# A change to a kernel

A Trainium2 kernel in Tile. Each change is traced through the code before it is run; then its result is given, and at the end why.

## The inputs

From the reference program:

~~~python
D_MODEL = 1024
BATCH = 1
SEQ = 512
DEPTH = 2
GRID_W = 64
CTX_LEN = 256
N_MIXERS = 2
N_LAYERS_NA = (DEPTH + N_MIXERS - 1) // N_MIXERS
N_LAYERS_LRU = DEPTH // N_MIXERS
N_SUBLAYERS = 3
N_MOD = 3 * N_SUBLAYERS
FFN_HIDDEN = 256 * ((8 * D_MODEL // 3 + 255) // 256)
NA_HEADS = 16
NA_HEAD_DIM = D_MODEL // NA_HEADS
NA_WIN_ROWS = 8
NA_WIN_COLS = 16
ROPE_BASE = 10000.0
ROPE_PAIRS_PER_AXIS = NA_HEAD_DIM // 4
LRU_WIDTH = 5 * D_MODEL // 4
LRU_BLOCKS = 10
LRU_BLOCK_W = LRU_WIDTH // LRU_BLOCKS
LRU_C = 8.0
CONV_W = 4
CONV_PAD_LEFT = 2
CONV_PAD_RIGHT = CONV_W - 1 - CONV_PAD_LEFT
RMS_EPS = 1e-6
FFN_RES_WEIGHT = 0.5
kernel_name = 'hybrid_natten_rglru_macaron_dit'
_drawn_inputs = setup_inputs
def setup_inputs(seed: int = 0) -> dict:
    key = jax.random.key(seed)
    ks = jax.random.split(key, 24)
    f32 = jnp.float32
    def nrm(k, shape, scale):
        return jax.random.normal(k, shape, f32) * scale
    a_pow = jax.random.uniform(ks[21], (N_LAYERS_LRU, 2, LRU_WIDTH), f32, 0.9, 0.999)
    s = a_pow ** (1.0 / LRU_C)
    return {
        'x': nrm(ks[0], (BATCH, SEQ, D_MODEL), 1.0),
        'c': nrm(ks[1], (BATCH, D_MODEL), 1.0),
        'ctx': nrm(ks[2], (BATCH, CTX_LEN, D_MODEL), 1.0),
        'c_ctx': nrm(ks[3], (D_MODEL,), 1.0),
        'ada_w': nrm(ks[4], (DEPTH, D_MODEL, N_MOD * D_MODEL), D_MODEL ** -0.5),
        'ada_b': nrm(ks[5], (DEPTH, N_MOD * D_MODEL), 0.01),
        'norm_pre': 1.0 + nrm(ks[6], (DEPTH, N_SUBLAYERS, D_MODEL), 0.05),
        'norm_post': 1.0 + nrm(ks[7], (DEPTH, N_SUBLAYERS, D_MODEL), 0.05),
        'ffn_w_gate': nrm(ks[8], (DEPTH, 2, D_MODEL, FFN_HIDDEN), D_MODEL ** -0.5),
        'ffn_w_up': nrm(ks[9], (DEPTH, 2, D_MODEL, FFN_HIDDEN), D_MODEL ** -0.5),
        'ffn_w_down': nrm(ks[10], (DEPTH, 2, FFN_HIDDEN, D_MODEL), FFN_HIDDEN ** -0.5),
        'na_w_qkv': nrm(ks[11], (N_LAYERS_NA, D_MODEL, 3 * D_MODEL), D_MODEL ** -0.5),
        'na_w_o': nrm(ks[12], (N_LAYERS_NA, D_MODEL, D_MODEL), D_MODEL ** -0.5),
        'na_rpb': nrm(ks[13], (N_LAYERS_NA, NA_HEADS, 2 * NA_WIN_ROWS - 1, 2 * NA_WIN_COLS - 1), 0.1),
        'lru_w_in': nrm(ks[14], (N_LAYERS_LRU, D_MODEL, 2 * LRU_WIDTH), D_MODEL ** -0.5),
        'lru_conv_w': nrm(ks[15], (N_LAYERS_LRU, CONV_W, LRU_WIDTH), CONV_W ** -0.5),
        'lru_conv_b': nrm(ks[16], (N_LAYERS_LRU, LRU_WIDTH), 0.01),
        'lru_w_a': nrm(ks[17], (N_LAYERS_LRU, 2, LRU_BLOCKS, LRU_BLOCK_W, LRU_BLOCK_W), LRU_BLOCK_W ** -0.5),
        'lru_b_a': nrm(ks[18], (N_LAYERS_LRU, 2, LRU_WIDTH), 0.01),
        'lru_w_x': nrm(ks[19], (N_LAYERS_LRU, 2, LRU_BLOCKS, LRU_BLOCK_W, LRU_BLOCK_W), LRU_BLOCK_W ** -0.5),
        'lru_b_x': nrm(ks[20], (N_LAYERS_LRU, 2, LRU_WIDTH), 0.01),
        'lru_lambda': jnp.log(s) - jnp.log1p(-s),
        'lru_w_o': nrm(ks[22], (N_LAYERS_LRU, LRU_WIDTH, D_MODEL), LRU_WIDTH ** -0.5),
    }
def setup_inputs(seed=0):
    import zlib
    import numpy as np
    out = dict(_drawn_inputs(seed))
    spreads = {}
    factors = {'na_rpb': 4.676, 'lru_conv_b': 8.0, 'lru_b_a': 64.0, 'lru_b_x': 46.347}
    for name, (base, spread) in spreads.items():
        noise = np.random.default_rng([zlib.crc32(name.encode()), seed]).standard_normal(out[name].shape)
        drawn = base * np.exp(spread * noise) if base else spread * noise
        out[name] = jnp.asarray(drawn.astype(out[name].dtype))
    for name, factor in factors.items():
        out[name] = (out[name] * factor).astype(out[name].dtype)
    return out
~~~

## The kernel

This version passes the check below. Parts that the changes do not touch are left out, as marked.

~~~python
import numpy as np
import concourse.bass as bass
import concourse.tile as tile
from concourse import mybir
from contextlib import ExitStack
F32 = mybir.dt.float32
F32R = mybir.dt.float32r
AF = mybir.ActivationFunctionType
ALU = mybir.AluOpType
PSUM = bass.MemoryType.PSUM
D = 1024
KT = 8
S, SC = 512, 256
NTOK = S + SC
FH = 2816
LW = 1280
NH, HD = 16, 64
NEG = -1.0e30
ROUNDS = [[(0, 0), (0, 1)], [(0, 3), (0, 4)], [(0, 2), (0, 5)], [(0, 6), (0, 7)], [(0, 8), (1, 2)],
          [(1, 0), (1, 1)], [(1, 3), (1, 4)], [(1, 5), (1, 8)], [(1, 6), (1, 7)]]
WHERE = {m: (r, 2 * j) for r, ms in enumerate(ROUNDS) for j, m in enumerate(ms)}
class Net:
    def __init__(self, tc, a, out, stop=None):
        self.tc, self.nc, self.a, self.out, self.stop = tc, tc.nc, a, out, stop
    def ps(self, name):
        return self.psum.tile([128, 512], F32, name=name, tag="ps")
    def raw(self):
        return self.rawp.tile([128, 2048], F32, name="raw", tag="raw")
    def split(self, raw):
        nc = self.nc
        w = self.wp.tile([128, 2, 1024], F32R, name="w", tag="w")
        nc.scalar.copy(w[:, 0], raw)
        nc.vector.tensor_sub(w[:, 1], raw, w[:, 0].bitcast(F32))
        return w
    def load_w(self, src, shape):
        raw = self.raw()
        n = int(np.prod(shape))
        self.nc.sync.dma_start(raw[:, :n].rearrange("p (a b) -> p a b", a=shape[0]), src)
        return [self.split(raw[:, i:i + 1024]) for i in range(0, n, 1024)]
    def mm3(self, ps, l, r, first, last):
        t = self.nc.tensor
        t.matmul(ps, l[0], r[0], start=first, stop=False)
        t.matmul(ps, l[0], r[1], start=False, stop=False)
        t.matmul(ps, l[1], r[0], start=False, stop=last)
    def round_to(self, hi, lo, src, eng_hi="scalar"):
        nc = self.nc
        if eng_hi == "scalar":
            nc.scalar.copy(hi, src)
        elif eng_hi == "vector":
            nc.vector.tensor_copy(hi, src)
        else:
            nc.gpsimd.tensor_scalar(hi, src, 1.0, None, op0=ALU.mult)
        nc.vector.tensor_sub(lo, src, hi.bitcast(F32))
    def ada_round(self, r):
        nc, a = self.nc, self.a
        ps = self.ps("ada")
        for kt in range(KT):
            raw = self.raw()
            for j, (i, m) in enumerate(ROUNDS[r]):
                nc.sync.dma_start(raw[:, j * 1024:(j + 1) * 1024],
                                  a["ada_w"][i, kt * 128:(kt + 1) * 128, m * 1024:(m + 1) * 1024])
            for j in range(4):
                nc.tensor.matmul(ps[32 * j:32 * j + 32], self.ccol[:, kt], raw[:, j * 512:(j + 1) * 512],
                                 start=kt == 0, stop=kt == KT - 1)
        bb = self.adap.tile([128, 512], F32, name="bb", tag="bb")
        nc.sync.dma_start(bb, a["ada_rows"][r])
        gg = self.adap.tile([128, 512], F32, name="gg", tag="gg")
        nc.sync.dma_start(gg, a["gain_rows"][r])
        nc.vector.scalar_tensor_tensor(bb, ps, self.mod_c[:, r:r + 1], bb, op0=ALU.add, op1=ALU.add)
        nc.vector.scalar_tensor_tensor(gg, bb, self.mod_c[:, 9 + r:10 + r], gg, op0=ALU.mult, op1=ALU.mult)
        nc.sync.dma_start(self.mod[r], gg)
    def mod_row(self, pool, i, m, ctx, name):
        r, j = WHERE[i, m]
        t = pool.tile([128, 2, 512], F32, name=name, tag="pab", bufs=4)
        ap = self.mod[r]
        self.nc.sync.dma_start(t, bass.AP(tensor=ap.tensor, offset=ap.offset + (32 * j + ctx) * 512,
                                          ap=[[0, 128], [32 * 512, 2], [1, 512]]))
        return t.rearrange("p a b -> p (a b)")
    def rstd(self, pool, src):
        nc = self.nc
        junk = pool.tile([128, 1024], F32, name="junk", tag="junk", bufs=1)
        ms = pool.tile([128, 1], F32, name="ms", tag="ms", bufs=6)
        nc.scalar.activation(junk, src, AF.Square, scale=1.0 / 32.0, accum_out=ms)
        nc.gpsimd.tensor_scalar(ms, ms, 1e-6, None, op0=ALU.add)
        nc.gpsimd.tensor_tensor(ms, ms, self.mhalf, op=ALU.pow)
        return ms
    def mods(self, pool, res, nrm, ctx):
        return (self.mod_row(pool, res[0], 3 * res[1] + 2, ctx, "P") if res else None,
                self.mod_row(pool, nrm[0], 3 * nrm[1] + 1, ctx, "A") if nrm else None,
                self.mod_row(pool, nrm[0], 3 * nrm[1], ctx, "B") if nrm else None)
    def boundary(self, pool, res, nrm, toks, hT=None):
        nc = self.nc
        held = None
        for t in toks:
            ctx = int(t >= 4)
            if held != ctx:
                P, A, B = self.mods(pool, res, nrm, ctx)
                held = ctx
            x = pool.tile([128, 1024], F32, name="x", tag="x", bufs=3)
            if t in self.x_saved:
                nc.sync.dma_start(x, self.xs[t * 128:(t + 1) * 128])
            elif ctx:
                nc.sync.dma_start(x, self.a["ctx"][0, (t - 4) * 128:(t - 3) * 128])
            else:
                src = self.a["x"][0].rearrange("(r g c) d -> g r c d", g=4, c=16)[t]
                for r in range(8):
                    nc.sync.dma_start(x[r * 16:(r + 1) * 16], src[r])
            if res:
                y = self.Y[t]
                rs = self.rstd(pool, y)
                nc.vector.scalar_tensor_tensor(y, y, rs, P, op0=ALU.mult, op1=ALU.mult)
                nc.gpsimd.tensor_add(x, x, y)
                if nrm is None:
                    dst = self.out[0].rearrange("(r g c) d -> g r c d", g=4, c=16)[t]
                    for r in range(8):
                        nc.sync.dma_start(dst[r], x[r * 16:(r + 1) * 16])
                else:
                    nc.sync.dma_start(self.xs[t * 128:(t + 1) * 128], x)
                    self.x_saved.add(t)
            if nrm:
                rs = self.rstd(pool, x)
                n = pool.tile([128, 1024], F32, name="n", tag="n", bufs=2)
                nc.vector.scalar_tensor_tensor(n, x, rs, A, op0=ALU.mult, op1=ALU.mult)
                nc.gpsimd.tensor_add(n, n, B)
                for q in range(2):
                    p = self.ps("nt")
                    for k in range(4):
                        nc.tensor.transpose(p[:, k * 128:(k + 1) * 128],
                                            n[:, (4 * q + k) * 128:(4 * q + k + 1) * 128], self.ident)
                    hs = hT[:, :, 4 * q:4 * q + 4, t * 128:(t + 1) * 128]
                    self.round_to(hs[:, 0], hs[:, 1], p.rearrange("p (k n) -> p k n", k=4))
    def new_hT(self):
        return self.hp.tile([128, 2, KT, NTOK], F32R, name="hT", tag="hT")
    def new_Y(self):
        return [self.yp.tile([128, 1024], F32, name=f"y{t}", tag=f"y{t}") for t in range(6)]
    def down(self, lhs, wd, toks, first):
        nc = self.nc
        for t in toks:
            for h in range(2):
                ps = self.ps("dn")
                for c in range(2):
                    l = lhs(c, t)
                    self.mm3(ps, l, [wd[c][:, q, h * 512:(h + 1) * 512] for q in range(2)], c == 0, c == 1)
                y = self.Y[t][:, h * 512:(h + 1) * 512]
                if first:
                    nc.scalar.copy(y, ps)
                else:
                    nc.vector.tensor_add(y, ps, y)
    def up_proj(self, wts, hT, o, n, c):
        ps = self.ps("up")
        for kt in range(KT):
            w = wts[kt // 4].rearrange("p q (k n) -> p q k n", k=4)[:, :, kt % 4, c * 128:(c + 1) * 128]
            self.mm3(ps[:, :n], [w[:, 0], w[:, 1]], [hT[:, 0, kt, o:o + n], hT[:, 1, kt, o:o + n]],
                     kt == 0, kt == KT - 1)
        return ps[:, :n]
    def ffn(self, i, s, hT, halves, fill, after):
        nc, a = self.nc, self.a
        f = s // 2
        n = 128 * len(halves[0])
        self.Y = self.new_Y()
        pool = self.fp
        wg, wu, wd = a["ffn_w_gate"][i, f], a["ffn_w_up"][i, f], a["ffn_w_down"][i, f]
        NP = FH // 256
        ht, dw = {}, {}
        def gate_up(p, j, g, u):
            st = {}
            for c in range(2):
                ps = self.up_proj(g, hT, j * n, n, c)
                st[c] = pool.tile([128, n], F32, name="s", tag="s", bufs=3 * 384 // n)
                nc.scalar.activation(st[c], ps, AF.Silu)
            for c in range(2):
                ps = self.up_proj(u, hT, j * n, n, c)
                h32 = pool.tile([128, n], F32, name="h32", tag="h32", bufs=3)
                nc.vector.tensor_mul(h32, ps, st[c])
                h = ht[p, c, j] = pool.tile([128, 2, n], F32R, name="h", tag="h", bufs=6)
                self.round_to(h[:, 0], h[:, 1], h32)
        def dn(p, j):
            t0 = halves[j][0]
            self.down(lambda c, t: [ht[p, c, j][:, q, (t - t0) * 128:(t - t0 + 1) * 128] for q in range(2)],
                      dw[p], halves[j], p == 0)
        for p in range(NP):
            cols = slice(p * 256, (p + 1) * 256)
            g = self.load_w(wg[:, cols].rearrange("(k p) n -> p k n", p=128), (8, 256))
            u = self.load_w(wu[:, cols].rearrange("(k p) n -> p k n", p=128), (8, 256))
            gate_up(p, 0, g, u)
            if p:
                dn(p - 1, 1)
            dw[p] = self.load_w(wd[cols].rearrange("(k p) n -> p k n", p=128), (2, 1024))
            if p in (0, NP - 1):
                dn(p, 0)
            if p == NP - 1:
                after(0)
            gate_up(p, 1, g, u)
            if p not in (0, NP - 1):
                dn(p, 0)
            for r in fill.get(p, ()):
                self.ada_round(r)
        dn(NP - 1, 1)
        after(1)
    def rows_gemm(self, hT, w, cols, groups, evac):
        wts = [t for half in range(2) for t in
               self.load_w(w[half * 512:(half + 1) * 512, cols].rearrange("(k p) n -> p k n", p=128), (4, 512))]
        for toks in groups:
            ps = {}
            for k2 in range(4):
                for t in toks:
                    if k2 == 0:
                        ps[t] = self.ps("rg")
                    for k in range(2):
                        kt = k2 * 2 + k
                        self.mm3(ps[t], [hT[:, q, kt, t * 128:(t + 1) * 128] for q in range(2)],
                                 [wts[k2][:, q, k * 512:(k + 1) * 512] for q in range(2)], kt == 0, kt == KT - 1)
            for t in toks:
                evac(t, ps[t])
    def qkv(self, hT, pool, QT, KTt, V):
        nc, a = self.nc, self.a
        rope = pool.tile([128, 4, 2, 2, HD], F32, name="rope")
        nc.sync.dma_start(rope, a["rope"])
        for hb in range(2):
            for kind, dst in enumerate((QT, KTt, None)):
                def evac(t, ps, kind=kind, dst=dst, hb=hb):
                    if kind == 2:
                        nc.scalar.copy(V[t][:, hb * 512:(hb + 1) * 512], ps)
                        return
                    t1 = pool.tile([128, 512], F32, name="t1", tag="t1", bufs=3)
                    if t < 4:
                        t2 = pool.tile([128, 512], F32, name="t2", tag="t2", bufs=2)
                        cs = rope[:, t, kind, 0][:, None, :].to_broadcast([128, 8, HD])
                        sn = rope[:, t, kind, 1].rearrange("p (s d) -> p s d", s=2)
                        sn = sn[:, None].to_broadcast([128, 8, 2, HD // 2])
                        nc.vector.tensor_mul(t1.rearrange("p (h d) -> p h d", h=8),
                                             ps.rearrange("p (h d) -> p h d", h=8), cs)
                        v4 = ps.rearrange("p (h s d) -> p h s d", h=8, s=2)
                        nc.vector.tensor_mul(t2.rearrange("p (h s d) -> p h s d", h=8, s=2), v4[:, :, ::-1, :], sn)
                        nc.gpsimd.tensor_add(t1, t1, t2)
                    else:
                        nc.scalar.activation(t1, ps, AF.Copy, scale=0.125 if kind == 0 else 1.0)
                    p = self.ps("qt")
                    for k in range(4):
                        nc.tensor.transpose(p[:, k * 128:(k + 1) * 128], t1[:, k * 128:(k + 1) * 128], self.ident)
                    nc.scalar.copy(dst[:, 4 * hb:4 * hb + 4, t * 128:(t + 1) * 128],
                                   p.rearrange("p (k n) -> p k n", k=4))
                self.rows_gemm(hT, a["na_w_qkv"][0], slice(kind * 1024 + hb * 512, kind * 1024 + (hb + 1) * 512),
                               ((0, 1, 2), (3, 4, 5)), evac)
    def attention(self, pool, psum, QT, KTt, V, OT):
        nc, a = self.nc, self.a
        mask = pool.tile([128, 7, 128], F32, name="mask")
        nc.sync.dma_start(mask, a["na_mask"])
        bias = {}
        def load_bias(hp):
            for h in range(2):
                raw = pool.tile([128, 8, 48], F32, name="rpb", tag="rpb", bufs=2)
                src = a["rpb"]
                for r in range(8):
                    nc.sync.dma_start(raw[r * 16:(r + 1) * 16],
                                      bass.AP(tensor=src.tensor, offset=src.offset + ((2 * hp + h) * 15 + r) * 64,
                                              ap=[[1, 16], [64, 8], [1, 48]]))
                rv = raw[:, ::-1, ::-1].rearrange("p r (g c) -> p g r c", g=3)
                bm = bias[hp, h] = pool.tile([128, 7, 128], F32, name="bm", tag="bm", bufs=4)
                for o, g0, ng in ((0, 1, 2), (2, 0, 3), (5, 0, 2)):
                    nc.gpsimd.tensor_add(bm[:, o:o + ng].rearrange("p g (r c) -> p g r c", r=8),
                                         rv[:, g0:g0 + ng],
                                         mask[:, o:o + ng].rearrange("p g (r c) -> p g r c", r=8))
        units = [(hp, t) for hp in range(8) for t in range(6)]
        Ps, Ds, PTs = {}, {}, {}
        def span(t):
            if t >= 4:
                return 0, 0, 0
            g0, g1 = max(0, t - 1), min(3, t + 1)
            return g0, (g1 - g0 + 1) * 128, 0 if t == 0 else 5 if t == 3 else 2
        def scores(i):
# ... lines 272 to 276 left out
            for h in range(2):
                bank = psum.tile([128, 512], F32, name="sl", tag="s", bufs=4)
# ... lines 279 to 281 left out
                psc[h] = bank[:, nl:n] if n <= 512 else psum.tile([128, 512], F32, name="sc", tag="s", bufs=4)[:, :256]
            for h in range(2):
                nc.tensor.matmul(psc[h], q[h], KTt[64 * h:64 * h + 64, hp, 512:768], start=True, stop=True)
            st = pool.tile([128, 12], F32, name="st", tag="st", bufs=4)
            P = Ps[i] = [pool.tile([128, 640], F32, name="P", tag="P", bufs=4) for h in range(2)]
            sb = {}
            for h in range(2 if nl else 0):
                sb[h] = pool.tile([128, 384], F32, name="sb", tag="sb", bufs=3)[:, :nl]
# ... lines 290 to 305 left out
            for h in range(2):
                dg = pool.tile([128, 128], F32, name="dg", tag="dg", bufs=4)
                nc.vector.tensor_scalar(dg, self.ident, st[:, 10 + h:11 + h], None, op0=ALU.mult)
                Ds[i].append(dg)
        def probs(i):
# ... lines 311 to 313 left out
            PT = PTs[i] = pool.tile([128, 2, 640], F32, name="PT", tag="PT", bufs=2)
            for h in range(2 if nl else 0):
                pp = psum.tile([128, 512], F32, name="ptl", tag="pt", bufs=3)
                for b in range(nb):
                    nc.tensor.matmul(pp[:, b * 128:(b + 1) * 128], Ps[i][h][:, b * 128:(b + 1) * 128], Ds[i][h], start=True, stop=True)
                nc.scalar.copy(PT[:, h, :nl], pp[:, :nl])
            pp = psum.tile([128, 2, 256], F32, name="ptc", tag="pt", bufs=3)
            for h in range(2):
                for b in range(2):
                    nc.tensor.matmul(pp[:, h, b * 128:(b + 1) * 128], Ps[i][h][:, nl + b * 128:nl + (b + 1) * 128], Ds[i][h],
                                     start=True, stop=True)
            nc.vector.tensor_copy(PT[:, :, nl:nl + 256], pp)
        def values(i):
            hp, t = units[i]
            g0, nl, _ = span(t)
            blocks = list(range(g0, g0 + nl // 128)) + [4, 5]
            o = psum.tile([128, 512], F32, name="o", tag="o", bufs=1)[:, :128]
            for bi, kb in enumerate(blocks):
                for h in range(2):
                    nc.tensor.matmul(o[64 * h:64 * h + 64], V[kb][:, (2 * hp + h) * 64:(2 * hp + h + 1) * 64],
                                     PTs[i][:, h, bi * 128:(bi + 1) * 128], start=bi == 0, stop=bi == len(blocks) - 1)
            ot = OT[:, :, hp, t * 128:(t + 1) * 128]
            self.round_to(ot[:, 0], ot[:, 1], o)
        load_bias(0)
        for i in range(len(units) + 2):
            if i < len(units):
                hp, t = units[i]
                if t == 2 and hp < 7:
                    load_bias(hp + 1)
                scores(i)
            if 0 <= i - 2:
                values(i - 2)
            if 0 <= i - 1 < len(units):
                probs(i - 1)
    def attn_out(self, OT, after):
        self.Y = self.new_Y()
        for j, toks in enumerate(((0, 1, 2), (3, 4, 5))):
            for h in range(2):
                def evac(t, ps, h=h):
                    self.nc.scalar.copy(self.Y[t][:, h * 512:(h + 1) * 512], ps)
                self.rows_gemm(OT, self.a["na_w_o"][0], slice(h * 512, (h + 1) * 512), (toks,), evac)
            after(j)
    def lru_params(self, pool):
        nc, a = self.nc, self.a
        pc = pool.tile([128, 110], F32, name="lru_cols")
        nc.sync.dma_start(pc, a["lru_cols"])
        hb = pool.tile([128, 40], F32, name="lru_hb")
        nc.vector.tensor_scalar(hb, pc[:, 50:90], 0.5, None, op0=ALU.mult)
        lam = pc[:, 90:110]
        e = pool.tile([128, 20], F32, name="lru_e")
        s = pool.tile([128, 20], F32, name="lru_s")
        s2 = pool.tile([128, 20], F32, name="lru_s2")
        acc = pool.tile([128, 20], F32, name="lru_acc")
        ch = pool.tile([128, 20], F32, name="lru_ch")
# ... lines 368 to 383 left out
    def lru(self, hT, pool, pool2, after):
        nc, a = self.nc, self.a
        w_in = a["lru_w_in"][0]
        NU = 771
        LAT, CTX = slice(0, 512), slice(515, 771)
        K1, K3 = float(np.sqrt(2.0 / np.pi)), 0.044715
        pc, hb, ch = self.lru_params(pool)
        nat = lambda x: x.rearrange("p (r g c) -> p g r c", r=8, g=4)
        grp = lambda x: x.rearrange("p (g r c) -> p g r c", g=4, r=8)
        Ub = [pool.tile([128, 774], F32, name=f"U{c}") for c in range(2)]
        for U in Ub:
            for z in (slice(0, 2), slice(514, 517), slice(773, 774)):
                nc.vector.memset(U[:, z], 0.0)
        TR = [pool.tile([128, 2, NU], F32, name=f"TR{c}") for c in range(2)]
        TI = [pool.tile([128, 2, NU], F32, name=f"TI{c}") for c in range(2)]
# ... lines 399 to 401 left out
        def w_cols(o):
            return self.load_w(w_in[:, o:o + 256].rearrange("(k p) n -> p k n", p=128), (8, 256))
        def inp(p):
            wr = w_cols(LW + p * 256)
            for c in range(2):
                blk = 2 * p + c
                U = Ub[c]
                ps = self.up_proj(wr, hT, 0, 512, c)
                nc.scalar.copy(nat(U[:, 2:514]), grp(ps))
                ps = self.up_proj(wr, hT, 512, 256, c)
                nc.scalar.copy(U[:, 517:773], ps)
                u = pool.tile([128, NU], F32, name="u", tag="u", bufs=4)
                nc.scalar.activation(u, U[:, 0:NU], AF.Identity, bias=pc[:, 40 + blk:41 + blk], scale=pc[:, blk:blk + 1])
                for tap in range(1, 4):
                    nc.vector.scalar_tensor_tensor(u, U[:, tap:tap + NU], pc[:, tap * 10 + blk:tap * 10 + blk + 1], u,
                                                   op0=ALU.mult, op1=ALU.add)
                ur = pool.tile([128, 2, NU], F32R, name="ur", tag="ur", bufs=2)
                self.round_to(ur[:, 0], ur[:, 1], u)
                us[p, c] = (u, ur)
            wg = w_cols(p * 256)
            for c in range(2):
                ps = self.up_proj(wg, hT, 0, 512, c)
                z2 = pool2.tile([128, 512], F32, name="z2", tag="z2", bufs=5)
                nc.scalar.activation(z2, ps, AF.Square)
                nc.vector.scalar_tensor_tensor(z2, z2, 1.0 / K3, ps, op0=ALU.add, op1=ALU.mult)
                nc.scalar.activation(z2, z2, AF.Tanh, scale=K3 * K1)
                nc.vector.scalar_tensor_tensor(z2, z2, 1.0, ps, op0=ALU.add, op1=ALU.mult)
                G[p, c] = z2
        def gates(p):
            raw = self.raw()
            rv = raw[:, :1024].rearrange("p (g d c n) -> p g d c n", g=2, d=2, c=2)
            for g, nm in enumerate(("lru_w_a", "lru_w_x")):
                for d in range(2):
                    nc.sync.dma_start(rv[:, g, d], a[nm][0, d, 2 * p:2 * p + 2].rearrange("c k n -> k c n"))
            wax = self.split(raw[:, :1024])
            for c in range(2):
                u, ur = us[p, c]
                blk = 2 * p + c
                A2 = pool.tile([128, 2, NU], F32, name="A", tag="A", bufs=2)
# ... lines 441 to 449 left out
                for d in range(2):
# ... lines 451 to 454 left out
                    sq = pool.tile([128, NU], F32, name="sq", tag="sq", bufs=2)
# ... lines 456 to 460 left out
            Y = self.yp.tile([128, 1024], F32, name=f"og{p}", tag=f"y{p}")
# ... lines 462 to 487 left out
        ps = {}
        for p in range(5):
            wo = self.load_w(a["lru_w_o"][0, p * 256:(p + 1) * 256].rearrange("(k p) n -> p k n", p=128), (2, 1024))
            for c in range(2):
                o = pool2.tile([128, 2, 512], F32R, name="og", tag="og", bufs=3)
                self.round_to(o[:, 0], o[:, 1], og[p, c])
                og[p, c] = o
            for t in range(4):
                for h in range(2):
                    if p == 0:
                        ps[t, h] = self.ps("wo")
                    for c in range(2):
                        self.mm3(ps[t, h], [og[p, c][:, q, t * 128:(t + 1) * 128] for q in range(2)],
                                 [wo[c][:, q, h * 512:(h + 1) * 512] for q in range(2)], p == c == 0, p == 4 and c == 1)
        self.Y = self.new_Y()
        for t in range(4):
            nc.scalar.copy(self.Y[t][:, :512], ps[t, 0])
            nc.vector.tensor_copy(self.Y[t][:, 512:], ps[t, 1])
    def build(self):
        nc, tc, a = self.nc, self.tc, self.a
        self.x_saved = set()
        self.mod = nc.dram_tensor("mod_rows", (9, 128, 512), F32, kind="Internal").ap()
        self.xs = nc.dram_tensor("x_rows", (NTOK, D), F32, kind="Internal").ap()
        H6 = ((0, 1, 2), (3, 4, 5))
        H4 = ((0, 1), (2, 3))
        with ExitStack() as es:
            def sub(stack, name, **k):
                k.setdefault("bufs", 1)
                return stack.enter_context(tc.tile_pool(name=name, reuse_waits="tile", **k))
            cst = sub(es, "const")
            self.hp, self.yp, self.adap = sub(es, "hT"), sub(es, "y"), sub(es, "ada")
            self.rawp = sub(es, "raw", bufs=2)
            self.ccol = cst.tile([128, KT, 32], F32, name="ccol")
            nc.sync.dma_start(self.ccol, a["c_cols"])
            nc.scalar.activation(self.ccol, self.ccol, AF.Silu)
            self.ident = cst.tile([128, 128], F32, name="ident")
            nc.sync.dma_start(self.ident, a["ident"])
            self.mod_c = cst.tile([128, 18], F32, name="mod_c")
            nc.sync.dma_start(self.mod_c, a["mod_c"])
            self.mhalf = cst.tile([128, 1], F32, name="mhalf")
            nc.vector.memset(self.mhalf, -0.5)
            def ffn_pools(st):
                self.psum = sub(st, "ps", bufs=8, space=PSUM)
                self.bp = sub(st, "bnd")
                self.fp = sub(st, "ffn")
                self.wp = sub(st, "w", bufs=6)
            def run(n, res, nrm, halves, body):
                hT = self.new_hT() if nrm else None
                stop = self.stop == n
                body(lambda j: self.boundary(self.bp, res, None if stop else nrm, [t for t in halves[j] if not stop or t < 4], hT))
                return hT, stop
            with ExitStack() as st:
                ffn_pools(st)
                self.ada_round(0)
                hT = self.new_hT()
                self.boundary(self.bp, None, (0, 0), range(6), hT)
                old = hT
                fill = {1: [1], 4: [2], 7: [3]}
                hT, stop = run(0, (0, 0), (0, 1), H6, lambda after: self.ffn(0, 0, old, H6, fill, after))
                if stop:
                    return
            with ExitStack() as st:
                qk = sub(st, "qk")
                QT = qk.tile([128, 8, NTOK], F32, name="QT")
                KTt = qk.tile([128, 8, NTOK], F32, name="KT")
                V = [self.yp.tile([128, 1024], F32, name=f"v{t}", tag=f"y{t}") for t in range(6)]
                with ExitStack() as st2:
                    self.psum = sub(st2, "ps", bufs=8, space=PSUM)
                    pool = sub(st2, "rope")
                    self.wp = sub(st2, "w", bufs=6)
                    self.qkv(hT, pool, QT, KTt, V)
                OT = self.new_hT()
                with ExitStack() as st2:
                    psum = sub(st2, "pa", space=PSUM)
                    pool = sub(st2, "att")
                    self.attention(pool, psum, QT, KTt, V, OT)
            with ExitStack() as st:
                ffn_pools(st)
                hT, stop = run(1, (0, 1), (0, 2), H6, lambda after: self.attn_out(OT, after))
                if stop:
                    return
                h2 = hT
                hT, stop = run(2, (0, 2), (1, 0), H6, lambda after: self.ffn(0, 2, h2, H6, {0: [4], 3: [5], 6: [6]}, after))
                if stop:
                    return
                h3 = hT
                hT, stop = run(3, (1, 0), (1, 1), H6, lambda after: self.ffn(1, 0, h3, H6, {1: [7], 4: [8]}, after))
                if stop:
                    return
            with ExitStack() as st:
                self.psum = sub(st, "ps", bufs=8, space=PSUM)
                pool = sub(st, "lru")
                pool2 = sub(st, "lru2")
                self.wp = sub(st, "w", bufs=4)
                self.lru(hT, pool, pool2, None)
            with ExitStack() as st:
                ffn_pools(st)
                def post(after):
                    after(0)
                    after(1)
                hT, stop = run(4, (1, 1), (1, 2), H4, post)
                if stop:
                    return
                h5 = hT
                run(5, (1, 2), None, H4, lambda after: self.ffn(1, 2, h5, H4, {}, after))
_WEIGHTS = ["x", "ctx", "ada_w", "ffn_w_gate", "ffn_w_up", "ffn_w_down", "na_w_qkv", "na_w_o", "lru_w_in", "lru_w_a",
            "lru_w_x", "lru_w_o"]
def _arrays(inp):
    f = np.float32
    o = {n: np.ascontiguousarray(inp[n]) for n in _WEIGHTS}
    cc = np.zeros((128, KT, 32), f)
    cc[:, :, 0] = np.asarray(inp["c"]).reshape(KT, 128).T
    cc[:, :, 1] = np.asarray(inp["c_ctx"]).reshape(KT, 128).T
    o["c_cols"] = cc
    ada_b, pre, post = (np.asarray(inp[n]) for n in ("ada_b", "norm_pre", "norm_post"))
    ar, gr, mc = np.zeros((9, 128, 512), f), np.ones((9, 128, 512), f), np.zeros((128, 18), f)
    mc[:, 9:] = 1.0
    for r, ms in enumerate(ROUNDS):
        for j, (i, m) in enumerate(ms):
            for h in range(2):
                q = 32 * (2 * j + h)
                ar[r, q:q + 2] = ada_b[i, m * 1024 + h * 512:m * 1024 + (h + 1) * 512]
                if m % 3 == 1:
                    gr[r, q:q + 2] = pre[i, m // 3, h * 512:(h + 1) * 512]
                    mc[q:q + 2, r] = 1.0
                elif m % 3 == 2:
                    gr[r, q:q + 2] = post[i, m // 3, h * 512:(h + 1) * 512]
                    mc[q:q + 2, 9 + r] = 1.0 if m == 5 else 0.5
    o["ada_rows"], o["gain_rows"], o["mod_c"] = ar, gr, mc
    o["ident"] = np.eye(128, dtype=f)
    t = np.arange(S)
    inv = np.power(f(10000.0), -np.arange(16, dtype=f) / f(16.0)).astype(f)
    ang = np.concatenate([(t // 64).astype(f)[:, None] * inv, (t % 64).astype(f)[:, None] * inv], -1)
    cos, sin = np.cos(ang).astype(f), np.sin(ang).astype(f)
    tab = np.stack([np.concatenate([cos, cos], -1), np.concatenate([-sin, sin], -1)])
    tab = tab.reshape(2, 8, 4, 16, HD).transpose(1, 3, 2, 0, 4).reshape(128, 4, 1, 2, HD)
    o["rope"] = np.ascontiguousarray(np.concatenate([tab * f(0.125), tab], 2))
    mask = np.zeros((8, 16, 7, 8, 16), f)
    for b, (G, g) in enumerate(((0, 0), (0, 1), (1, 0), (1, 1), (1, 2), (3, 2), (3, 3))):
        col = 16 * G + np.arange(16)
        st = np.clip(col - 8, 0, 48)
        kc = 16 * g + np.arange(16)
        ok = (kc[None] >= st[:, None]) & (kc[None] < st[:, None] + 16)
        mask[:, :, b] = np.where(ok, f(0), f(NEG))[None, :, None, :]
    o["na_mask"] = mask.reshape(128, 7, 128)
    o["rpb"] = np.pad(np.asarray(inp["na_rpb"])[0, :, ::-1, ::-1], ((0, 0), (0, 0), (16, 17)))
    cw, cb, ba, bx, lam = (np.asarray(inp[n]) for n in ("lru_conv_w", "lru_conv_b", "lru_b_a", "lru_b_x", "lru_lambda"))
    rows = np.concatenate([v[0].reshape(-1, 128) for v in (cw, cb, ba, bx, lam)])
    o["lru_cols"] = np.ascontiguousarray(rows.T)
    return o
def kernel(**inputs):
# ... lines 639 to 642 left out
    for name, v in _arrays(inputs).items():
        v = np.ascontiguousarray(v)
        arrays["in_" + name] = v
        aps[name] = nc.dram_tensor("in_" + name, v.shape, mybir.dt.from_np(v.dtype), kind="ExternalInput").ap()
    out = nc.dram_tensor("out_0", (1, S, D), F32, kind="ExternalOutput").ap()
# ... lines 648 to 652 left out
~~~

## The check

Each version is built for the chip and then run in the instruction-level simulator with its race detector on. The run must end, and the outputs must be finite and agree with the reference within bounds. A version can fail by a data race, a semaphore race, a deadlock, NaN or inf, wrong values, a read of memory that it has not written, or a refusal by the build. The simulator fills memory that was never written with NaN and refuses most reads of bytes that still belong to an earlier tile. Tile gives a tile its slot at its first write; tiles of one tag take their slots in the order in which the code first writes them, while other ready work may be reordered; a deadlock over slots is found when the kernel is built.

## Change 1, to the kernel above

~~~diff
--- before.py
+++ after.py
@@ -22,6 +22,18 @@
 class Net:
     def __init__(self, tc, a, out, stop=None):
         self.tc, self.nc, self.a, self.out, self.stop = tc, tc.nc, a, out, stop
+        self.clk, self.pend, self.units = 0.0, [], []
+    def poll(self):
+        while self.pend and self.pend[0][0] <= self.clk:
+            self.pend.pop(0)[2]()
+    def need(self, toks):
+        while any(t in toks for _, t, _ in self.pend):
+            self.pend.pop(0)[2]()
+    def later(self, tok, lat, step, fn):
+        ready = self.clk + lat
+        if self.pend:
+            ready = max(ready, self.pend[-1][0] + step)
+        self.pend.append((ready, tok, fn))
     def ps(self, name):
         return self.psum.tile([128, 512], F32, name=name, tag="ps")
     def raw(self):
@@ -39,6 +51,8 @@
         return [self.split(raw[:, i:i + 1024]) for i in range(0, n, 1024)]
     def mm3(self, ps, l, r, first, last):
         t = self.nc.tensor
+        n = int(np.prod(ps.shape[1:]))
+        self.clk += 3 * max(0.107, n / 2400.0 + 0.0025)
         t.matmul(ps, l[0], r[0], start=first, stop=False)
         t.matmul(ps, l[0], r[1], start=False, stop=False)
         t.matmul(ps, l[1], r[0], start=False, stop=last)
@@ -51,24 +65,42 @@
         else:
             nc.gpsimd.tensor_scalar(hi, src, 1.0, None, op0=ALU.mult)
         nc.vector.tensor_sub(lo, src, hi.bitcast(F32))
-    def ada_round(self, r):
+    def ada_units(self, rounds):
         nc, a = self.nc, self.a
-        ps = self.ps("ada")
-        for kt in range(KT):
-            raw = self.raw()
+        todo = [(r, kt) for r in rounds for kt in range(KT)]
+        raws, ps = {}, {}
+        def load(k):
+            if k >= len(todo):
+                return
+            r, kt = todo[k]
+            raws[k] = self.arp.tile([128, 2048], F32, name="araw", tag="araw")
             for j, (i, m) in enumerate(ROUNDS[r]):
-                nc.sync.dma_start(raw[:, j * 1024:(j + 1) * 1024],
+                nc.sync.dma_start(raws[k][:, j * 1024:(j + 1) * 1024],
                                   a["ada_w"][i, kt * 128:(kt + 1) * 128, m * 1024:(m + 1) * 1024])
+        def step(k):
+            r, kt = todo[k]
+            if k == 0:
+                for q in range(self.arp_bufs):
+                    load(q)
+            if kt == 0:
+                ps[r] = self.ps("ada")
             for j in range(4):
-                nc.tensor.matmul(ps[32 * j:32 * j + 32], self.ccol[:, kt], raw[:, j * 512:(j + 1) * 512],
+                nc.tensor.matmul(ps[r][32 * j:32 * j + 32], self.ccol[:, kt], raws[k][:, j * 512:(j + 1) * 512],
                                  start=kt == 0, stop=kt == KT - 1)
-        bb = self.adap.tile([128, 512], F32, name="bb", tag="bb")
-        nc.sync.dma_start(bb, a["ada_rows"][r])
-        gg = self.adap.tile([128, 512], F32, name="gg", tag="gg")
-        nc.sync.dma_start(gg, a["gain_rows"][r])
-        nc.vector.scalar_tensor_tensor(bb, ps, self.mod_c[:, r:r + 1], bb, op0=ALU.add, op1=ALU.add)
-        nc.vector.scalar_tensor_tensor(gg, bb, self.mod_c[:, 9 + r:10 + r], gg, op0=ALU.mult, op1=ALU.mult)
-        nc.sync.dma_start(self.mod[r], gg)
+            self.clk += 0.92
+            load(k + self.arp_bufs)
+            if kt == KT - 1:
+                bb = self.adap.tile([128, 512], F32, name="bb", tag="bb")
+                nc.sync.dma_start(bb, a["ada_rows"][r])
+                gg = self.adap.tile([128, 512], F32, name="gg", tag="gg")
+                nc.sync.dma_start(gg, a["gain_rows"][r])
+                nc.vector.scalar_tensor_tensor(bb, ps[r], self.mod_c[:, r:r + 1], bb, op0=ALU.add, op1=ALU.add)
+                nc.vector.scalar_tensor_tensor(gg, bb, self.mod_c[:, 9 + r:10 + r], gg, op0=ALU.mult, op1=ALU.mult)
+                nc.sync.dma_start(self.mod[r], gg)
+        return [lambda k=k: step(k) for k in range(len(todo))]
+    def fill(self):
+        if self.units:
+            self.units.pop(0)()
     def mod_row(self, pool, i, m, ctx, name):
         r, j = WHERE[i, m]
         t = pool.tile([128, 2, 512], F32, name=name, tag="pab", bufs=4)
@@ -109,7 +141,7 @@
                 y = self.Y[t]
                 rs = self.rstd(pool, y)
                 nc.vector.scalar_tensor_tensor(y, y, rs, P, op0=ALU.mult, op1=ALU.mult)
-                nc.gpsimd.tensor_add(x, x, y)
+                nc.vector.tensor_add(x, x, y)
                 if nrm is None:
                     dst = self.out[0].rearrange("(r g c) d -> g r c d", g=4, c=16)[t]
                     for r in range(8):
@@ -122,13 +154,16 @@
                 n = pool.tile([128, 1024], F32, name="n", tag="n", bufs=2)
                 nc.vector.scalar_tensor_tensor(n, x, rs, A, op0=ALU.mult, op1=ALU.mult)
                 nc.gpsimd.tensor_add(n, n, B)
-                for q in range(2):
-                    p = self.ps("nt")
-                    for k in range(4):
-                        nc.tensor.transpose(p[:, k * 128:(k + 1) * 128],
-                                            n[:, (4 * q + k) * 128:(4 * q + k + 1) * 128], self.ident)
-                    hs = hT[:, :, 4 * q:4 * q + 4, t * 128:(t + 1) * 128]
-                    self.round_to(hs[:, 0], hs[:, 1], p.rearrange("p (k n) -> p k n", k=4))
+                def turn(t=t, n=n):
+                    for q in range(2):
+                        p = self.ps("nt")
+                        for k in range(4):
+                            nc.tensor.transpose(p[:, k * 128:(k + 1) * 128],
+                                                n[:, (4 * q + k) * 128:(4 * q + k + 1) * 128], self.ident)
+                        self.clk += 0.86
+                        hs = hT[:, :, 4 * q:4 * q + 4, t * 128:(t + 1) * 128]
+                        self.round_to(hs[:, 0], hs[:, 1], p.rearrange("p (k n) -> p k n", k=4))
+                self.later(t, 14.0 if res else 9.0, 5.0, turn)
     def new_hT(self):
         return self.hp.tile([128, 2, KT, NTOK], F32R, name="hT", tag="hT")
     def new_Y(self):
@@ -137,6 +172,7 @@
         nc = self.nc
         for t in toks:
             for h in range(2):
+                self.poll()
                 ps = self.ps("dn")
                 for c in range(2):
                     l = lhs(c, t)
@@ -147,18 +183,21 @@
                 else:
                     nc.vector.tensor_add(y, ps, y)
     def up_proj(self, wts, hT, o, n, c):
+        self.poll()
+        self.need(range(o // 128, (o + n) // 128))
         ps = self.ps("up")
         for kt in range(KT):
             w = wts[kt // 4].rearrange("p q (k n) -> p q k n", k=4)[:, :, kt % 4, c * 128:(c + 1) * 128]
             self.mm3(ps[:, :n], [w[:, 0], w[:, 1]], [hT[:, 0, kt, o:o + n], hT[:, 1, kt, o:o + n]],
                      kt == 0, kt == KT - 1)
         return ps[:, :n]
-    def ffn(self, i, s, hT, halves, fill, after):
+    def ffn(self, i, s, hT, halves, rounds, after):
         nc, a = self.nc, self.a
         f = s // 2
         n = 128 * len(halves[0])
         self.Y = self.new_Y()
         pool = self.fp
+        self.units = self.ada_units(rounds)
         wg, wu, wd = a["ffn_w_gate"][i, f], a["ffn_w_up"][i, f], a["ffn_w_down"][i, f]
         NP = FH // 256
         ht, dw = {}, {}
@@ -183,18 +222,20 @@
             g = self.load_w(wg[:, cols].rearrange("(k p) n -> p k n", p=128), (8, 256))
             u = self.load_w(wu[:, cols].rearrange("(k p) n -> p k n", p=128), (8, 256))
             gate_up(p, 0, g, u)
+            self.fill()
             if p:
                 dn(p - 1, 1)
+            self.fill()
             dw[p] = self.load_w(wd[cols].rearrange("(k p) n -> p k n", p=128), (2, 1024))
             if p in (0, NP - 1):
                 dn(p, 0)
             if p == NP - 1:
                 after(0)
             gate_up(p, 1, g, u)
+            self.fill()
             if p not in (0, NP - 1):
                 dn(p, 0)
-            for r in fill.get(p, ()):
-                self.ada_round(r)
+            self.fill()
         dn(NP - 1, 1)
         after(1)
     def rows_gemm(self, hT, w, cols, groups, evac):
@@ -204,6 +245,8 @@
             ps = {}
             for k2 in range(4):
                 for t in toks:
+                    self.poll()
+                    self.need((t,))
                     if k2 == 0:
                         ps[t] = self.ps("rg")
                     for k in range(2):
@@ -511,11 +554,12 @@
         H6 = ((0, 1, 2), (3, 4, 5))
         H4 = ((0, 1), (2, 3))
         with ExitStack() as es:
+            es.enter_context(tc.manual_schedule(engines={mybir.EngineType.PE}))
             def sub(stack, name, **k):
                 k.setdefault("bufs", 1)
                 return stack.enter_context(tc.tile_pool(name=name, reuse_waits="tile", **k))
             cst = sub(es, "const")
-            self.hp, self.yp, self.adap = sub(es, "hT"), sub(es, "y"), sub(es, "ada")
+            self.hp, self.yp = sub(es, "hT"), sub(es, "y")
             self.rawp = sub(es, "raw", bufs=2)
             self.ccol = cst.tile([128, KT, 32], F32, name="ccol")
             nc.sync.dma_start(self.ccol, a["c_cols"])
@@ -531,6 +575,9 @@
                 self.bp = sub(st, "bnd")
                 self.fp = sub(st, "ffn")
                 self.wp = sub(st, "w", bufs=6)
+                self.adap = sub(st, "ada")
+                self.arp_bufs = 1
+                self.arp = sub(st, "araw", bufs=1)
             def run(n, res, nrm, halves, body):
                 hT = self.new_hT() if nrm else None
                 stop = self.stop == n
@@ -538,12 +585,12 @@
                 return hT, stop
             with ExitStack() as st:
                 ffn_pools(st)
-                self.ada_round(0)
                 hT = self.new_hT()
+                for u in self.ada_units([0]):
+                    u()
                 self.boundary(self.bp, None, (0, 0), range(6), hT)
                 old = hT
-                fill = {1: [1], 4: [2], 7: [3]}
-                hT, stop = run(0, (0, 0), (0, 1), H6, lambda after: self.ffn(0, 0, old, H6, fill, after))
+                hT, stop = run(0, (0, 0), (0, 1), H6, lambda after: self.ffn(0, 0, old, H6, [1, 2, 3], after))
                 if stop:
                     return
             with ExitStack() as st:
@@ -567,11 +614,11 @@
                 if stop:
                     return
                 h2 = hT
-                hT, stop = run(2, (0, 2), (1, 0), H6, lambda after: self.ffn(0, 2, h2, H6, {0: [4], 3: [5], 6: [6]}, after))
+                hT, stop = run(2, (0, 2), (1, 0), H6, lambda after: self.ffn(0, 2, h2, H6, [4, 5], after))
                 if stop:
                     return
                 h3 = hT
-                hT, stop = run(3, (1, 0), (1, 1), H6, lambda after: self.ffn(1, 0, h3, H6, {1: [7], 4: [8]}, after))
+                hT, stop = run(3, (1, 0), (1, 1), H6, lambda after: self.ffn(1, 0, h3, H6, [6, 7, 8], after))
                 if stop:
                     return
             with ExitStack() as st:
@@ -589,7 +636,7 @@
                 if stop:
                     return
                 h5 = hT
-                run(5, (1, 2), None, H4, lambda after: self.ffn(1, 2, h5, H4, {}, after))
+                run(5, (1, 2), None, H4, lambda after: self.ffn(1, 2, h5, H4, [], after))
 _WEIGHTS = ["x", "ctx", "ada_w", "ffn_w_gate", "ffn_w_up", "ffn_w_down", "na_w_qkv", "na_w_o", "lru_w_in", "lru_w_a",
             "lru_w_x", "lru_w_o"]
 def _arrays(inp):
~~~

### Trace

1. Hunks in order.
 - `Net.__init__` adds `clk`, `pend`, `units`; `poll`, `need`, `later` form a queue of deferred closures.
 - `mm3` adds modelled time to `clk`.
 - `ada_round` becomes `ada_units`, with pool `arp`, tag "araw" (8192 bytes per partition), tag "ps" for "ada", tags bb and gg.
 - `boundary`: the residual add moves to VectorE. The transposes and `round_to` into `hT` become `turn`, queued by `later`.
 - `down`, `up_proj` and `rows_gemm` call `poll`; the last two also call `need`.
 - `ffn` takes `rounds` and calls `fill()` four times per trip.
 - `build` puts TensorE under `manual_schedule`, moves `adap`, adds `arp` with one buffer, and redistributes rounds to [0], [1,2,3], [4,5], [6,7,8].

2. Are the new operands legal? `nc.vector.tensor_add(x, x, y)` has SBUF operands starting at partition 0 on an engine that reads SBUF. The `ada` matmuls keep shapes and flags: four outputs at partitions 0, 32, 64 and 96 of one bank. The Trainium skill gives the `has_written` clear as per bank and quadrant, so `start=kt == 0` for one j leaves the other quadrants' bits alone. Legal.

3. Are all mod rows written before they are read? Round 0 holds (0,0),(0,1), enough for norm (0,0). Rounds 1, 2, 3 give 24 units. `ffn` has 11 trips of 4 fills, 44 calls, so all run by trip 5, before `after(0)` at p = 10. Rounds 4 and 5 hold (0,8),(1,2),(1,0),(1,1): everything needed for res (0,2) and norm (1,0). Rounds 6 to 8 hold (1,3) to (1,8), all traced in `ffn(1, 0)` before its p = 10. Names and order agree.

4. Does "araw" with one buffer close a cycle? `step(0)` calls `load(0)`; its matmuls follow; `load(1)` is written after them and its slot opens when they finish. `raws[k]` always exists at step k. No cycle here.

5. Space in an FFN section, bytes per partition. hT 2·8·768·4 = 49152; six y 24576; bb and gg 4096; raw 16384; bnd 16384 + 4096 + 12288 + 8192 = 40960 plus ms; ffn 4608 + 4608 + 18432 = 27648; w 49152; const about 1612. The old total is about 213,600, already above 208 KiB (212,992), and that version builds, so this kernel's usable limit must be larger than that figure. The left-out lines of `kernel` may set it. The new total is about 221,800, below 224 KiB (229,376). This is a residual risk for a build refusal, not a finding.

6. First boundary: six `n` tiles on two buffers, with all turns deferred. The write of n2 waits for turn(0). `up_proj` calls `need(range(0, 3))`, which emits turns 0, 1, 2 before its first matmul. Nothing earlier on TensorE needs n2, and weight splits on ScalarE and VectorE may go ahead of the blocked writes. Turn(0) frees n0, n2 follows, and the chain moves.

7. The `hT` slot in FFN 0. `self.hp` has `bufs` 1 and `new_hT` uses one tag, so the new hT's first write (the `round_to` of the first turn) waits for every read of the old hT. `after(0)` comes before `gate_up(10, 1)`, which reads the old one. Time per `up_proj` with n = 384: 8·3·(0.16 + 0.0025) = 3.9. Its four polls fall at 0, 3.9, 7.8 and 11.7, and the first turn is ready at 14. No turn is emitted until `dn(10, 1)`, at 15.6, when every reader of the old hT is already in TensorE's stream. FFN 0 clears this hazard by the choice of 14.0.

8. Turns at the end of FFN 0. In `dn(10, 1)` the last poll is near 15.6 + 5·1.3 plus 3.4 for two turns, about 25.5, so turn(2) may just get out. `after(1)` then queues turns 3, 4, 5 and the `with` closes `bnd`, which holds their `n`. No line drains `pend` before the close. They are emitted in `qkv`, through `need((3,))` of the second token group. Reads of `n` are therefore traced after its pool has closed. If the release counts these readers, a new pool's tile over those bytes must wait for them. If that tile is a `w` weight, matmuls for tokens 0 to 2 wait on a turn placed behind them in the fixed TensorE order. Whether the builder refuses the late access or lays tiles this way is not settled by the printed lines. It is one serious place, kept open.

9. The same hT question in `run(1, ...)`, where OT is the old hT and shares the single slot. `attn_out` for j = 0 emits tokens 0, 1, 2 for both h, then `after(0)` at time T with `pend` empty, because `need` in `qkv` drained it. Turns are ready at T+14, T+19, T+24. Then j = 1 runs `rows_gemm` twice over tokens 3, 4, 5, reading OT. Each (k2, t) visit costs 2·3·(512/2400 + 0.0025) = 1.295, and there are 12 visits per h.
 - Visit 11 (h = 0, last): clk = T+14.2, turn(0) popped. Two "nt" banks; clk rises 1.72 to T+16.0.
 - Visits 12 and 13 (h = 1): clk 17.3 and 18.6 at the polls; "rg" for tokens 3 and 4 taken.
 - Visit 14: 19.9, turn(1) popped, two more "nt"; then "rg" for token 5. clk 21.6 before its matmuls.
 - Visit 15: 22.9, nothing.
 - Visit 16: 24.2, turn(2) popped, needing two more "nt".

10. Can those banks be released? Each "nt" is freed only after `round_to` writes the new `hs`. Its first write, in turn(0), needs the slot that OT holds. OT is released only after visits 16 to 23 of h = 1, which still read OT. So all "nt" banks stay held. The three "rg" of h = 1 stay held too, since their accumulation ends at k2 = 3.

11. Count at visit 16. The pool is `sub(st, "ps", bufs=8, space=PSUM)`: eight slots. Held: 3 rg + 4 nt = 7. The first nt of turn(2) makes 8. The second needs a ninth. The h = 0 rg banks were freed by `evac`, so they are not counted and cannot help.

12. Can TensorE pass the blocked transpose? `tc.manual_schedule(engines={mybir.EngineType.PE})` fixes TensorE to code order, and the remaining h = 1 matmuls follow turn(2). The cycle is: transpose q = 1 of turn(2) waits for a bank; banks wait for copies into the new hT; those wait for OT's release; that waits for matmuls behind the transpose. Before the change TensorE work could be reordered. Nothing in `need` holds the turns back, because it only forces them earlier.

13. Later places. `ffn(0, 2)` and `ffn(1, 0)` repeat step 7's timing. `post` leaves turns queued and `ffn(1, 2)` drains them through `need` within the same pools. The turns left after `run(3)` cross into the LRU section as in step 8.

14. Weighing. Steps 9 to 12 give a slot cycle from printed constants, independent of engine timing, since `clk` is computed while tracing. Step 8 adds either another cycle or a refusal on use of a closed pool, and step 5 a small space risk. The forecast is a deadlock over slots, found when the kernel is scheduled at build. The main rival is an outright build refusal.

Verdict before the run: it deadlocks (chance of passing: 4 in 100).

### Result

The version deadlocked.

~~~text
DeadlockException: Deadlock detected!
Tile araw_9107 (needed by I-9108, InstDMACopy from kernel.py::78) is waiting for a slot of tag 'araw' (without tag= or offset=, a tile's tag is its name) of pool 'araw' (bufs=1); all of that tag's slots are held by araw_9099.
Tile bb_10476 (needed by I-10477, InstDMACopy from kernel.py::94) is waiting for a slot of tag 'bb' (without tag= or offset=, a tile's tag is its name) of pool 'ada' (bufs=1); all of that tag's slots are held by bb_9719.
Tile gg_10478 (needed by I-10479, InstDMACopy from kernel.py::96) is waiting for a slot of tag 'gg' (without tag= or offset=, a tile's tag is its name) of pool 'ada' (bufs=1); all of that tag's slots are held by gg_9721.
Tile hT_8411 (needed by I-8756, InstTensorCopy from kernel.py::62) is waiting for a slot of tag 'hT' (without tag= or offset=, a tile's tag is its name) of pool 'hT' (bufs=1); all of that tag's slots are held by hT_5885.
Tile A_8922 (needed by I-8923, InstDMACopy from kernel.py::108) is waiting for a slot of tag 'pab' of pool 'bnd' (bufs=4); all of that tag's slots are held by A_8898, B_8900, P_8896, P_8920.
Tile w_8982 (needed by I-8983, InstTensorCopy from kernel.py::44) is waiting for a slot of tag 'w' (without tag= or offset=, a tile's tag is its name) of pool 'w' (bufs=6); all of that tag's slots are held by w_8779, w_8784, w_8787, w_8971, w_8974, w_8979.
Tile nt_8838 (needed by I-8839, InstMatmult from kernel.py::161) is waiting for a slot of tag 'ps' of pool 'ps' (bufs=8); all of that tag's slots are held by nt_8751, nt_8758, nt_8804, nt_8811, nt_8831, rg_8790, rg_8797, rg_8818.
Tile raw_9343 (needed by I-9344, InstDMACopy from kernel.py::50) is waiting for a slot of tag 'raw' (without tag= or offset=, a tile's tag is its name) of pool 'raw' (bufs=2); all of that tag's slots are held by raw_8977, raw_9117.
[cut]
~~~

## Trying a fix

Steps 9 to 12 found it. "nt_8838" lacks a "ps" slot: five "nt" and three "rg" fill "bufs=8", while "hT_8411" waits for "hT_5885". The repair can keep turns behind OT's readers; the poll in "rows_gemm" lets them in, and "need" already orders real inputs.

~~~diff
--- before.py
+++ after.py
@@ -246,5 +246,4 @@
             for k2 in range(4):
                 for t in toks:
-                    self.poll()
                     self.need((t,))
                     if k2 == 0:
~~~

In "attn_out", "need" for tokens 3 to 5 no longer meets turns 0 to 2, so all OT matmuls come first and the slot opens; the first "up_proj" then emits the turns. In "qkv" turns 3 to 5 wait for the second group, where at most eight banks (three "qt", three "rg", two "nt") are wanted. The FFN polls clear by 14.0 against 11.7. The main risk left is "n" being read after its pool closes, with the space total behind it. Chance of passing: 76 in 100.

The patched version passed the check.

The run confirms that keeping the clock-driven turns out of `rows_gemm` breaks the cycle; it was a run in the simulator, not on a chip. Two sentences of the try need care. `need` for tokens 3 to 5 never met turns 0 to 2, with or without the patch: it was `poll` that let them in. And the second group of `qkv` takes six "nt" banks, two for each of turns 3 to 5, not two in all; they come free as the group goes, because the new `hT` already holds the slot. The patch cures the fault for the check, with more order than needed in `qkv`, where the removed `poll` did no harm. In `attn_out` turns 0 to 2 now follow the second group; only their transposes could have gone earlier, since the copies into the new `hT` must wait for `OT`'s last reader. In `ffn` only 14.0 against 11.7 keeps the turns behind the readers of the old `hT`. Earlier turns there would not by themselves close a cycle: three turns hold six of the eight banks, and the remaining `up_proj` calls can go on with the other two.

## Why change 1 failed

The deciding rule, one slot until the last reader, comes from the code and the message. Pinning by `tc.manual_schedule(engines={mybir.EngineType.PE})` makes the traced place of a turn binding. Before the change the boundary also preceded the second group's reads in code, but TensorE work was not pinned.

On a chip. The build stops while the instructions are being ordered, so no program exists and nothing reaches a chip.

The trace in hindsight. The forecast was right, by the real cause. Steps 9 to 12 decided it and hold when recounted. Step 8 is false on how the last turns of FFN 0 come out. `need((3,))` would emit turn(3) alone. By the clock count, in the version with change 1 `poll` emits turn(3) at the last visit of the first token group in `qkv` (14.2 after `after(1)`, ready at 14), and `need((4,))` and `need((5,))` then emit the other two. Turn(2) also leaves one poll before the last of `dn(10, 1)`, at about 24.2. Neither slip touches steps 9 to 12, since `pend` is still empty at T.

Step 5's space doubt is settled: the patched version keeps the same pools and sizes and builds. Step 8's doubt is settled for the check: the patched version still leaves turns queued when `bnd` closes, and passes. That doubt rested partly on a guess about the builder's layout. Step 14 puts it as certain that step 8 adds another cycle or a refusal, and the patched version shows neither.

To carry over. When transposes are deferred into another matmul stream and TensorE is pinned to code order, check whether the single-slot tile they fill waits for matmuls placed after them. If it does, count the PSUM slots held at each insertion point: the order fails where a transpose needs a slot that cannot come free before those matmuls have run.
